# A change to a kernel

A Trainium2 kernel in raw Bass. Each change is traced through the code before it is run; then its result is given, and at the end why.

## The inputs

From the reference program:

~~~python
D_MODEL = 1024
BATCH = 1
SEQ = 256
DEPTH = 1
D_FF = 2816
F_GROUPS = 4
F_GROUP_CH = 128
F_WIDTH = F_GROUPS * F_GROUP_CH
DA_HEADS = 4
DA_HEAD_DIM = 64
DA_V_DIM = 2 * DA_HEAD_DIM
QK_WIDTH = DA_HEADS * 2 * DA_HEAD_DIM
V_WIDTH = DA_HEADS * DA_V_DIM
GATE_WIDTH = 2 * D_MODEL
IN_WIDTH = F_WIDTH + 2 * QK_WIDTH + V_WIDTH + GATE_WIDTH
REL_BUCKETS = 32
REL_MAX_DIST = 128
Q_BLOCK = 128
NORM_EPS = 1e-6
SUBLN_EPS = 1e-5
DEPTH_2 = 2
CHUNK = 64
N_A_LAYERS = DEPTH_2 // 2
N_B_LAYERS = DEPTH_2 - N_A_LAYERS
A_WIDTH = 2 * D_MODEL
A_GROUP_LEN = 128
A_HEAD_CH = 128
A_HEADS = A_WIDTH // A_HEAD_CH
B_HEAD_DIM = 64
B_HEADS = D_MODEL // B_HEAD_DIM
B_WIDTH = B_HEADS * B_HEAD_DIM
B_PREV_CHUNKS = 8
B_BAND = (B_PREV_CHUNKS + 1) * CHUNK
B_LEFT_PAD = B_PREV_CHUNKS * CHUNK
REL_CLIP = 256
N_REL = 2 * REL_CLIP + 1
EPS = 1e-6
NEG_INF = -1e30
_drawn_inputs = setup_inputs
def setup_inputs(seed=0):
    out = dict(first_inputs(seed))
    for name, value in second_inputs(seed + 1).items():
        if name != "x":
            out[name + "_2"] = value
    return out
def setup_inputs(seed=0):
    import zlib
    import numpy as np
    out = dict(_drawn_inputs(seed))
    spreads = {}
    factors = {'ffn1_norm': 4.879,
     'mix_norm': 2.947,
     'lambda_k1': 8.0,
     'lambda_q2': 8.0,
     'subln_g': 7.006,
     'ffn2_norm': 6.946,
     'a_norm_g_2': 3.753,
     'a_ln_g_2': 8.0,
     'a_ln_b_2': 8.0,
     'kv_norm_g_2': 8.0,
     'b_norm_g_2': 8.0,
     'final_norm_g_2': 2.843}
    for name, (base, spread) in spreads.items():
        noise = np.random.default_rng([zlib.crc32(name.encode()), seed]).standard_normal(out[name].shape)
        drawn = base * np.exp(spread * noise) if base else spread * noise
        out[name] = __import__('jax').numpy.asarray(drawn.astype(out[name].dtype))
    for name, factor in factors.items():
        out[name] = (out[name] * factor).astype(out[name].dtype)
    return out
~~~

## The kernel

This version passes the check below. Parts that the changes do not touch are left out, as marked.

~~~python
import itertools
from contextlib import ExitStack
import numpy as np
import concourse.bass as bass
from concourse import mybir
from concourse.alu_op_type import AluOpType as ALU
P = 128
TOK = 256
NT = TOK // P
D = 1024
KD = D // P
BC = 256
FF = 2816
NF = FF // BC
# ... lines 15 to 45 left out
NTH = {b: n for n, b in enumerate(BLOCKS)}
# ... lines 47 to 50 left out
for _n, _b in enumerate(BLOCKS):
# ... lines 52 to 63 left out
NTHW = {b: n for n, b in enumerate(WIDE)}
# ... lines 65 to 76 left out
def squares_done(g, t):
    return 2 * UNITS.index((g, t)) + 2
SEMS = {
# ... lines 80 to 93 left out
    "end_gain": "halves of the last gain in banks", "end_xg": "last norm: a half row of X times the gain",
    "end_row": "and times the power", "end_xq": "quarters of the last half row times the norm vector", "end_q": "and times the power", "end_var": "all but the last quarter row in its variance",
    "res": "half rows of X that took ACC", "ssq": "half rows squared", "var": "variances for GpSimd",
    "rsqrt": "powers by GpSimd", "xn": "half rows normalised", "xt_ps": "banks of transposed rows",
    "xt_hi": "their hi parts", "xt_lo": "their lo parts", "out_done": "output stored",
    "silu": "first gate (bank G) -> SA", "silu_first": "token tile 0 of the very first one", "h_first": "and of its h", "h_half": "first half of the last h of the first layer", "act_b": "second gate (bank U) -> SB", "h": "h in SBUF",
# ... lines 100 to 121 left out
    "a_xg": "half rows of X times the final norm's gain", "a_pair": "steps of the two norms' variances",
# ... lines 123 to 134 left out
def build(nc, T, out):
# ... lines 136 to 138 left out
    with ctx:
        KB = 1024
        cursor = [-(-nc.sbuf_base // 64) * 64]
        def at(name, cols, dt, offset):
            return nc.alloc_sbuf_tensor_at(name, [P, cols], dt, offset=offset)
# ... lines 144 to 147 left out
        def sb(name, cols, dt=f32):
            return at(name, cols, dt, region(4 * cols))
        RAW = [sb(f"raw{s}", KD * BC) for s in range(NRAW)]
        HI_ALL, LO_ALL = sb("hi", NHL * KD * BC, f32r), sb("lo", NHL * KD * BC, f32r)
        HI, LO = ([a[:, s * KD * BC:(s + 1) * KD * BC] for s in range(NHL)] for a in (HI_ALL, LO_ALL))
        X = sb("residual", NT * D)
        XN = sb("xn", NT * D)
        xn1 = cursor[0] - 4 * D
# ... lines 156 to 158 left out
        GAIN = [sb("gain0", D), sb("gain1", D)]
        G8, GC = GAIN[0][0:KD, 0:P], GAIN[0][:, 512:512 + KD]
        SA, SB, H = sb("stage_a", 512), sb("stage_b", 512), sb("h", 512)
# ... lines 162 to 164 left out
        ST = sb("stats", 112)
# ... lines 166 to 186 left out
        XTF, XTN = at("xT_first", NT * D, f32, r0 + 8 * KB), at("xT_normed", NT * D, f32, r0)
# ... lines 188 to 192 left out
        APAR = [at(f"ln_slices{b}", 3 * BC, f32, a0 + 3 * b * KB) for b in range(2)]
# ... lines 194 to 203 left out
        KT2, QT2 = SB, GAIN[0][:, 0:512]
# ... lines 205 to 208 left out
        S = {n: ctx.enter_context(nc.semaphore("s_" + n)) for n in SEMS}
# ... lines 210 to 214 left out
        def cols_of(w, j):
            return w.rearrange("(k p) c -> p k c", p=P)[:, :, bass.ts(j, BC)]
# ... lines 217 to 245 left out
        def load_half(sp, n, half):
            w, j = COLS[BLOCKS[n][:2]]
            rows = slice(4 * half, 4 * half + 4)
            sp.dma_start(v3(RAW[n][:, :], KD)[:, rows, :], cols_of(w, j + BLOCKS[n][2])[:, rows, :]).then_inc(
                full[n] if half else S[f"first{n}"], 16)
        def hi_half(act, half):
            act.wait_ge(*((full[1], LANDED[1]) if half else (S["first1"], 16)))
            c = slice(half * KD * BC // 2, (half + 1) * KD * BC // 2)
# ... lines 254 to 258 left out
        def lo_of_half(dve, half):
            dve.wait_ge(*((S["hi"], 2) if half else (S["hi_first"], 1)))
            c = slice(half * KD * BC // 2, (half + 1) * KD * BC // 2)
# ... lines 262 to 275 left out
        def lo_half(dve, n, half):
            if half == 0:
                dve.wait_ge(S["hi"], n + 1)
            c = slice(half * KD * BC // 2, (half + 1) * KD * BC // 2)
# ... lines 280 to 282 left out
        def load_x(engine, t, c):
            engine.dma_start(X[:, t * D + c * 512:t * D + (c + 1) * 512],
# ... lines 285 to 312 left out
        def wide_to_features(pe, b, banks, free, x=None):
# ... lines 314 to 327 left out
            of_hi(banks[0], slice(0, P), True)
            of_lo(banks[0], slice(0, P), False).then_inc(S["wide"], 1)
            pe.wait_ge(*free[1])
            of_lo(banks[1], slice(P, 2 * P), True)
            of_hi(banks[1], slice(P, 2 * P), False).then_inc(S["used"], 1)
        def summed(b, f):
            return S["wide_sum"], 2 * NTHW[b] + f + 1
        def to_tokens(pe, n, bank, x, tiles=range(NT), half_way=0, ks=range(KD)):
            wh, wl = v3(HI[n % NHL][:, :], KD), v3(LO[n % NHL][:, :], KD)
            for t in tiles:
                o = bank[:, t * BC:(t + 1) * BC]
# ... lines 339 to 364 left out
        def contract_part(pe, ph, i, t, halves=(0, 1), rs=range(2)):
# ... lines 366 to 368 left out
            for r in rs:
                hh, hl = (h[:, r * TOK + t * P:r * TOK + (t + 1) * P] for h in (xh, xl))
                for m, (a, w) in enumerate(((hh, wh), (hh, wl), (hl, wh))):
# ... lines 372 to 375 left out
        def contract_end(pe, half):
# ... lines 377 to 379 left out
            for r in range(2):
                hh, hl = (h[:, r * TOK + P:(r + 1) * TOK] for h in (xh, xl))
                for m, (a, w) in enumerate(((hh, wh), (hh, wl), (hl, wh))):
                    end = pe.matmul((R if half else ACC[3])[:, 0:BC], a, w[:, r, 512 + half * BC:512 + (half + 1) * BC],
# ... lines 384 to 410 left out
        def transposes_k(pe, t):
            for j, ks in enumerate(XK_PART):
                pe.wait_ge(S["xn"], rows_done(5, t, j // 2))
                for k in ks:
                    end = pe.transpose(xk_bank(t, k), XN[:, t * D + k * P:t * D + (k + 1) * P], IDENT[:, :])
# ... lines 416 to 420 left out
        def transposes(pe, q, t):
            g = q if q < 3 else q + 1
            for half in range(2):
                b = 2 * t + half
                pe.wait_ge(S["xn"], rows_done(g, t, half))
                for k in range(4):
                    c = t * D + (4 * half + k) * P
# ... lines 428 to 432 left out
        def first_block(pe, n, bank, t, ks):
            for k in ks:
                end = pe.matmul(bank[:, t * BC:(t + 1) * BC], XTF[:, t * D + k * P:t * D + (k + 1) * P],
                                v3(RAW[n][:, :], KD)[:, k, :], start=(k == 0), stop=(k == KD - 1))
            return end
        def x_transposes(pe, t, half):
            b = 2 * t + half
            pe.wait_ge(S[f"x_in{t}{half}"], 16)
            for k in range(4):
                c = t * D + (4 * half + k) * P
                end = pe.transpose(XBANK[b][:, k * P:(k + 1) * P], X[:, c:c + P], IDENT[:, :])
# ... lines 444 to 487 left out
        def pe_ffn(pe, ph, q, after=None):
            for i in range(NF):
# ... lines 490 to 506 left out
                else:
# ... lines 508 to 522 left out
                    if i == 1:
                        if ph == "ffn1":
                            pe.wait_ge(S["h_first"], 1)
                        for r in range(2):
                            for t in range(NT):
                                end = pe.transpose(M[:, r * TOK + t * P:r * TOK + (t + 1) * P],
                                                   H[:, t * BC + r * P:t * BC + (r + 1) * P], IDENT[:, :])
# ... lines 530 to 534 left out
                    else:
                        free = ([(S["res"], 8), (S["h"], H0[ph] + 1)] if i == 1 else [(S["h"], H0[ph] + 2)] * 2 if i == 2 else
# ... lines 537 to 546 left out
        def m_scores(pe, j):
# ... lines 548 to 553 left out
            for h in range(2):
                for qt in range(NT):
                    for s in range(2):
                        r = slice(s * DH, (s + 1) * DH)
# ... lines 558 to 562 left out
        def m_dft1(pe, j):
# ... lines 564 to 568 left out
            for t, bank in enumerate((M, R)):
# ... lines 570 to 574 left out
        def m_dft2(pe, j):
            pe.wait_ge(S["m_t1a"], 3 * (j + 1))
            pe.wait_ge(S["m_t1b"], 3 * (j + 1))
            for g in range(2):
                for c, o in enumerate((FTB[j][:, g * NCOS:(g + 1) * NCOS],
                                       FTB[j][:, 2 * NCOS + g * NSIN:2 * NCOS + (g + 1) * NSIN])):
                    for t in range(NT):
                        k = t * TOK + c * NCOS
                        end = pe.matmul(o, (SA, SB)[t][:, g * 256 + c * P:g * 256 + (c + 1) * P],
# ... lines 584 to 597 left out
        def m_pv(pe, j):
# ... lines 599 to 601 left out
            for qt in range(NT):
                for h in range(2):
                    for kt in range(2):
                        end = pe.matmul(PVB[j][:, (2 * qt + h) * P:(2 * qt + h + 1) * P],
                                        PT1[h][:, kt * TOK + qt * P:kt * TOK + (qt + 1) * P],
                                        V1[kt][:, j * BC + h * P:j * BC + (h + 1) * P], start=(kt == 0), stop=(kt == 1))
# ... lines 608 to 617 left out
        def pe_mixin(pe):
# ... lines 619 to 630 left out
            wide_to_features(pe, ("mixin", "k", 0), (U, ACC[2]), ((S["xt_lo"], 8), (S["res"], 4)))
# ... lines 632 to 693 left out
        def one_to_tokens(pe, n, bank, place, t, ks=range(KD)):
            wh, wl = v3(HI[n % NHL][:, :], KD), v3(LO[n % NHL][:, :], KD)
            o = bank[:, place * BC:(place + 1) * BC]
# ... lines 697 to 702 left out
        def pe_gmlp(pe):
# ... lines 704 to 708 left out
            pe.wait_ge(S["res"], 12)
# ... lines 710 to 724 left out
            def mix(i, bank):
# ... lines 726 to 730 left out
                for h in range(2):
                    w = WT[:, (2 * i + h) * P:(2 * i + h + 1) * P]
                    for g in range(NT):
                        end = pe.matmul(bank[:, h * TOK + g * P:h * TOK + (g + 1) * P],
                                        VL[i % 2][:, g * BC + h * P:g * BC + (h + 1) * P], w, start=True, stop=True)
# ... lines 736 to 774 left out
        def b_scores(pe, i):
            def tile1(bank, c, h):
                r, f = slice((h % 2) * DH, (h % 2 + 1) * DH), (h // 2) * TOK
                return pe.matmul(bank[:, c * TOK:(c + 1) * TOK], QT2[r, f + P:f + 2 * P], KT2[r, f:f + TOK],
                                 start=True, stop=True)
            def tile0(h):
                r, f = slice((h % 2) * DH, (h % 2 + 1) * DH), (h // 2) * TOK
# ... lines 782 to 793 left out
        def b_pT(pe, i):
            for bank in PT_ORDER[i]:
                pe.wait_ge(S["b_p"], 2 * i + 1 + (bank is R))
                if bank is R:
                    for h in range(4):
                        end = pe.transpose(R[:, h * P:(h + 1) * P], XN[:, D + h * P:D + (h + 1) * P], IDENT[:, :])
# ... lines 800 to 806 left out
        def v_of(i, kt, h):
            return V2[2 * (i // 2) + kt][:, (i % 2) * BC + h * DH:(i % 2) * BC + (h + 1) * DH]
# ... lines 809 to 879 left out
        def half_row(t, c):
            return slice(t * D + c * 512, t * D + (c + 1) * 512)
        def square(act, g, t, c):
            act.activation(SA[:, :] if (t, c) == (1, 0) else XN[:, half_row(t, c)], X[:, half_row(t, c)], ACT.Square,
                           scale=D ** -0.5,
                           accum_out=ST[:, 4 * g + 2 * t + c:4 * g + 2 * t + c + 1]).then_inc(S["ssq"], 1)
        def variance(dve, g, t):
            dve.wait_ge(S["ssq"], squares_done(g, t))
            c = RS_COL["norm", g, t][0]
            k = 4 * g + 2 * t
            dve.tensor_scalar(ST[:, c:c + 1], ST[:, k:k + 1], ST[:, k + 1:k + 2], 1e-6, ALU.add,
                              ALU.add).then_inc(S["var"], 1)
        def power(pool, what):
            c, w = RS_COL[what]
            pool.wait_ge(S["var"], RS_ORDER.index(what) + 1 + (what[0] == "pair"))
            pool.tensor_tensor(ST[:, c:c + w], ST[:, c:c + w], HALF[:, 0:w], ALU.pow).then_inc(S["rsqrt"], 1)
        def power_first(pool, t):
            pool.wait_ge(S["var"], RS_ORDER.index(("pair", t)) + 1)
            pool.tensor_tensor(ST[:, 104 + t:105 + t], ST[:, 38 + 2 * t:39 + 2 * t], HALF[:, 0:1],
                               ALU.pow).then_inc(S["rsqrt"], 1)
        def rows(dve, g, t, dst):
# ... lines 901 to 904 left out
            for n in range(2):
                dve.scalar_tensor_tensor(out=dst[:, half_row(t, n)], in0=X[:, half_row(t, n)], scalar=ST[:, c:c + 1],
                                         in1=GAIN[g % 2][:, n * 512:(n + 1) * 512], op0=ALU.mult,
                                         op1=ALU.mult).then_inc(S["xn"], 1)
        def add_acc(dve, t, c, scale):
            dve.scalar_tensor_tensor(out=X[:, half_row(t, c)], in0=ACC[2 * t + c][:, :], scalar=scale,
                                     in1=X[:, half_row(t, c)], op0=ALU.mult, op1=ALU.add).then_inc(S["res"], 1)
        def xt_dst(x, b):
            t, half = b // 2, b % 2
            return v3(x[:, :], KD)[:, 4 * half:4 * half + 4, t * P:(t + 1) * P]
        def xt_hi(act, q, x, b):
            act.wait_ge(S["xt_ps"], 4 * q + b + 1)
            act.activation(xt_dst(x[0], b), v3(xt_bank(q, b)[:, :], 4), ACT.Copy).then_inc(S["xt_hi"], 1)
        def xt_lo(dve, q, x, b):
            dve.wait_ge(S["xt_hi"], 4 * q + b + 1)
            dve.tensor_tensor(xt_dst(x[1], b), v3(xt_bank(q, b)[:, :], 4), xt_dst(x[0], b).bitcast(f32),
                              ALU.subtract).then_inc(S["xt_lo"], 1)
        CG = GAIN[1][:, 0:2 * KD]
        def gain_of(norm, k):
            return CG[:, KD * norm + k:KD * norm + k + 1]
        def xk_to(x, t, k):
            return v3(x[:, :], KD)[:, k, t * P:(t + 1) * P]
        def xk_hi(act, norm, t, j):
            act.wait_ge(S["xt_ps"], 16 + 3 * t + j + 1)
            act.wait_ge(S["gain1"], 16 * 3)
            if norm:
                act.wait_ge(S["xt_lo"], 16 + 2 * t + j // 2 + 1)
            for k in XK_PART[j]:
                end = act.activation(xk_to((XT if norm else XK)[0], t, k), xk_bank(t, k), ACT.Copy, scale=gain_of(norm, k))
            end.then_inc(S["xk_hi"], 1)
        def xk_lo(dve, norm, t, j):
            x = XT if norm else XK
            dve.wait_ge(S["xk_hi"], 6 * norm + 3 * t + j + 1)
            for k in XK_PART[j]:
                end = dve.scalar_tensor_tensor(out=xk_to(x[1], t, k), in0=xk_bank(t, k), scalar=gain_of(norm, k),
                                               in1=xk_to(x[0], t, k).bitcast(f32), op0=ALU.mult, op1=ALU.subtract)
            if j:
                end.then_inc(S["xt_lo"], 1)
        def rows_plain(dve, g, t):
            what = ("norm", g, t)
            c = RS_COL[what][0]
            dve.wait_ge(S["rsqrt"], RS_ORDER.index(what) + 1)
            for n in range(2):
                dve.tensor_scalar(XN[:, half_row(t, n)], X[:, half_row(t, n)], ST[:, c:c + 1], None,
                                  ALU.mult).then_inc(S["xn"], 1)
        def xf(b):
            return v3(XTF[:, b * 512:(b + 1) * 512], 4)
        def xt_first(dve, b):
            dve.wait_ge(S["xt_ps"], b + 1)
            dve.tensor_tensor(xf(b), v3(XBANK[b][:, :], 4), fbc(GC[:, 4 * (b % 2):4 * (b % 2) + 4], P),
                              ALU.mult).then_inc(S[f"xf{b}"], 1)
        def normed(b):
            return v3(XTN[:, b * 512:(b + 1) * 512], 4)
        def norm_first(dve, b):
            dve.wait_ge(S["rb"], b // 2 + 1)
            dve.wait_ge(S[f"xf{b}"], 1)
            dve.tensor_tensor(normed(b), xf(b), RB[b // 2].unsqueeze(1).broadcast_to([P, 4, P]), ALU.mult).then_inc(S["xn"], 1)
        def xt_hi_first(act, b):
            act.wait_ge(S["xn"], b + 1)
            act.activation(xt_dst(XT[0], b), normed(b), ACT.Copy).then_inc(S["xt_hi"], 1)
        def xt_lo_first(dve, b):
            dve.wait_ge(S["xt_hi"], b + 1)
            dve.tensor_tensor(xt_dst(XT[1], b), normed(b), xt_dst(XT[0], b).bitcast(f32), ALU.subtract).then_inc(S["xt_lo"], 1)
        def h_hi(act, ph, i):
            if ph == "chunk":
                if i > 1:
                    act.wait_ge(S["used"], NTH[ph, CONTRACT[ph], i - 2] + 1)
            elif 0 < i < COUNT[ph] - 1:
                act.wait_ge(S["used"], NTH[ph, CONTRACT[ph], i - 1] + 1)
            if ph in ("ffn1", "ffn2") and i == 0:
                act.wait_ge(S["hT"], 1 if ph == "ffn1" else 2)
                act.activation(HH[:, :], M[:, :], ACT.Copy).then_inc(S["hh"], 1)
                return
            act.wait_ge(S["h"], H0[ph] + i + 1)
            if (ph, i) == ("ffn1", NF - 1):
                act.wait_ge(S["h_half"], 1)
            act.activation(h_parts(ph, i)[0][:, :], H[:, :], ACT.Copy).then_inc(S["hh"], 1)
        LAST = D + 512
        def act_end(act):
            act.wait_ge(S["gain1"], 16 * 4)
            for c, bank in enumerate((G, U)):
                act.activation(bank[:, :], GAIN[1][:, c * 512:(c + 1) * 512], ACT.Copy).then_inc(S["end_gain"], 1)
            for t, c in ((0, 0), (0, 1), (1, 0)):
                act.wait_ge(S["res"], 16 + 2 * t + c + 1)
                square(act, 7, t, c)
            for n, k in enumerate((31, 108)):
                act.wait_ge(S["res"], 19 + n + 1)
                cols = slice(LAST + n * BC, LAST + (n + 1) * BC)
                act.activation(SB[:, n * BC:(n + 1) * BC], X[:, cols], ACT.Square, scale=D ** -0.5,
                               accum_out=ST[:, k:k + 1]).then_inc(S["ssq"], 1)
            k = RS_COL["norm", 7, 1][0]
            act.wait_ge(S["rsqrt"], RS_ORDER.index(("norm", 7, 1)) + 1)
            act.wait_ge(S["end_xg"], 1)
            o = XN[:, half_row(1, 0)]
            act.activation(o, o, ACT.Copy, scale=ST[:, k:k + 1]).then_inc(S["end_row"], 1)
            act.wait_ge(S["end_row"], 1)
            store(act, 1, 0)
        def act_turn_twice(act, r, g, n):
            for t in range(NT):
                for c in range(2):
                    act.wait_ge(S["res"], 4 * r + 2 * t + c + 1)
                    square(act, g, t, c)
                if t:
                    hi(act, n + 2)
                for j in range(3):
                    xk_hi(act, 0, t, j)
            for j in range(3):
                xk_hi(act, 1, 0, j)
            hi(act, n + 3)
            for j in range(3):
                xk_hi(act, 1, 1, j)
        def act_turn(act, r, g, q, x, n):
            hi(act, n + 1)
            if q == 4:
                act_turn_twice(act, r, g, n)
                return
            for t in range(NT):
                for c in range(2):
                    act.wait_ge(S["res"], 4 * r + 2 * t + c + 1)
                    square(act, g, t, c)
                hi(act, n + 2 + t)
                xt_hi(act, q, x, 2 * t)
                xt_hi(act, q, x, 2 * t + 1)
        def wide_act(act, b, banks, dst, f, scale=1.0):
            if f:
                act.wait_ge(S["used"], NTH[b] + 1)
            else:
                act.wait_ge(S["wide"], NTHW[b] + 1)
            act.activation(dst[:, f * TOK:(f + 1) * TOK], banks[f][:, TOK:512], ACT.Copy,
                           scale=scale).then_inc(S["wide_r"], 1)
        def act_ffn2(act):
            for i in range(1, NF):
                gate, up = ("ffn2", "gate", i), ("ffn2", "up", i)
                n = NTH[gate]
                hi(act, n + LEAD)
                act.wait_ge(S["h"], H0["ffn2"] + i)
                wide_act(act, gate, (G, U), WG, 0)
                wide_act(act, gate, (G, U), WG, 1)
                if i == 1:
                    h_hi(act, "ffn2", 0)
                hi(act, n + 1 + LEAD)
                act.wait_ge(*summed(gate, 1))
                act.activation(SA[:, :], WG[:, :], ACT.Silu).then_inc(S["silu"], 1)
                wide_act(act, up, up_banks(i), WU, 0)
                wide_act(act, up, up_banks(i), WU, 1)
                if i < NF - 1:
                    h_hi(act, "ffn2", i)
                    hi(act, n + 2 + LEAD)
            for half, (h, count, hh) in enumerate((("f_h", 1, "f_hh"), ("h", H0["ffn2"] + NF, "hh"))):
                c = slice(half * TOK, (half + 1) * TOK)
                act.wait_ge(S[h], count)
                act.activation(HH_LAST[:, c], H[:, c], ACT.Copy).then_inc(S[hh], 1)
        def wide_iteration_act(act, i):
            gate, up = ("ffn1", "gate", i), ("ffn1", "up", i)
            n = NTH[gate]
            hi(act, n + LEAD)
            act.wait_ge(S["h"], i)
            wide_act(act, gate, (G, U), SA, 0)
            bias_sign(act, step_at(i, 0))
            wide_act(act, gate, (G, U), SA, 1)
            hi(act, n + 1 + LEAD)
            act.wait_ge(*summed(gate, 1))
            act.activation(SA[:, :], SA[:, :], ACT.Silu).then_inc(S["silu"], 1)
            wide_act(act, up, (G, U), SB, 0)
            bias_sign(act, step_at(i, 1))
            wide_act(act, up, (G, U), SB, 1)
            hi(act, n + 2 + LEAD)
            bias_sign(act, step_at(i, 2))
            bias_sign(act, step_at(i, 3))
            h_hi(act, "ffn1", i)
        def act_ffn(act, ph):
            for i in range(NF if ph == "ffn1" else 1):
                n = NTH[ph, "gate", i]
# ... lines 1078 to 1085 left out
                if (ph, i) == ("ffn2", 0):
                    act.wait_ge(S["pair0"], PAIR0["ffn2"])
                    act.activation(SA[:, 0:BC], G[:, 0:BC], ACT.Silu).then_inc(S["pair_silu"], 1)
                    act.wait_ge(S["used"], n + 2)
                    act.activation(SA[:, BC:512], U[:, 0:BC], ACT.Silu).then_inc(S["silu"], 1)
# ... lines 1091 to 1097 left out
                else:
# ... lines 1099 to 1101 left out
                    else:
                        for t in range(NT):
                            c = slice(t * BC, (t + 1) * BC)
                            k = RS_COL["norm", 0, t][0]
                            act.activation(SA[:, c], G[:, c], ACT.Silu, scale=ST[:, k:k + 1]).then_inc(S[("silu_first", "silu")[t]], 1)
# ... lines 1107 to 1121 left out
        def m_softmax_act(act, j):
            for b in range(4):
                act.wait_ge(S["m_neg"], 2 * j + b // 2 + 1)
                for s in range(2):
                    o = XN[:, b * 512 + s * TOK:b * 512 + (s + 1) * TOK]
                    act.activation(o, o, ACT.Exp, bias=ST[:, 80 + 2 * b + s:81 + 2 * b + s],
                                   accum_out=ST[:, 88 + 2 * b + s:89 + 2 * b + s]).then_inc(S["m_exp"], 1)
        def t1_act(act, n):
            act.wait_ge(S["m_t1_ps"], n)
            for bank, dst, sem in ((M, SA, "m_t1a"), (R, SB, "m_t1b")):
# ... lines 1132 to 1134 left out
                for c, sign in enumerate((1.0, -1.0)):
                    act.activation(full[:, :, c, NCH:P], half[:, :, c, 63:0:-1], ACT.Copy, scale=sign).then_inc(S[sem], 1)
# ... lines 1137 to 1202 left out
        def act_gates(act):
# ... lines 1204 to 1207 left out
            def gate_b(i):
                act.wait_ge(*summed(("gates", "gb", i), 1))
                act.activation(SB[:, :], (SB if i else KT1)[:, :], ACT.Sigmoid).then_inc(S["act_b"], 1)
# ... lines 1211 to 1232 left out
            right("gb", 1, SB)
# ... lines 1234 to 1241 left out
            right("gb", 2, SB)
# ... lines 1243 to 1250 left out
            right("gb", 3, SB)
            hi(act, n + 16)
            gate_b(3)
            for half, (h, hh) in enumerate((("g_h", "g_hh"), ("h", "hh"))):
                c = slice(half * TOK, (half + 1) * TOK)
# ... lines 1256 to 1263 left out
        def act_pair(act, n):
            hi(act, n + 1)
            def square_to(m, src, k):
                if m > 1:
                    act.wait_ge(S["ssq"], 12 + m - 1)
                act.activation((SA, SB)[m % 2][:, :], src, ACT.Square, scale=D ** -0.5,
                               accum_out=ST[:, k:k + 1]).then_inc(S["ssq"], 1)
            def square_x(m, t, c):
                act.wait_ge(S["res"], 8 + 2 * t + c + 1)
                square_to(m, X[:, half_row(t, c)], 12 + 2 * t + c)
# ... lines 1274 to 1289 left out
        def act_gmlp(act):
# ... lines 1291 to 1309 left out
            def gelu(i):
                act.wait_ge(*summed(("gmlp", "u", i), 1))
                act.activation(SB[:, :], WU[:, :], ACT.Gelu_apprx_tanh).then_inc(S["act_b"], 1)
# ... lines 1313 to 1328 left out
            for i in range(2, 8):
# ... lines 1330 to 1339 left out
                if i < 7:
# ... lines 1341 to 1343 left out
                    act.activation(SB[:, :], WU[:, :], ACT.Gelu_apprx_tanh).then_inc(S["act_b"], 1)
# ... lines 1345 to 1348 left out
            act.activation(SB[:, 0:TOK], U[:, 0:TOK], ACT.Gelu_apprx_tanh).then_inc(S["last_u"], 1)
# ... lines 1350 to 1352 left out
            act.activation(SB[:, TOK:512], G[:, TOK:512], ACT.Gelu_apprx_tanh).then_inc(S["act_b"], 1)
            act.wait_ge(S["h"], H0["gmlp"] + 8)
            act.activation(HH_LAST[:, TOK:512], H[:, TOK:512], ACT.Copy).then_inc(S["hh"], 1)
        def act_chunk(act):
# ... lines 1357 to 1383 left out
            def exps(i):
                for c in range(8):
                    h = c % 4
                    o = XN[:, h * TOK:(h + 1) * TOK] if c < 4 else XN[:, D + h * P:D + (h + 1) * P]
                    if c % 4 == 0:
                        act.wait_ge(S["b_neg"], 2 * i + c // 4 + 1)
                    act.activation(o, o, ACT.Exp, bias=ST[:, 80 + c:81 + c],
                                   accum_out=ST[:, 88 + c:89 + c]).then_inc(S["b_exp"], 1)
            def p_t(i):
                if i:
                    act.wait_ge(S["b_pv"], i)
                for bank in PT_ORDER[i]:
                    if bank is not R:
                        two = slice(2, 4) if bank is U else slice(0, 2)
# ... lines 1398 to 1440 left out
            wide_q(3)
            p_t(2)
            warm(act, ACT.Silu)
            hi(act, n + 17)
            wide_z(2)
            z(2)
            warm(act, ACT.Exp)
            hi(act, n + 18)
            exps(3)
            wide_z(3)
            warm(act, ACT.Silu)
            z(3)
            hi(act, n + 19)
            h_hi(act, "chunk", 2)
            p_t(3)
            h_hi(act, "chunk", 3)
        def h_lo(dve, ph, i):
            dve.wait_ge(S["hh"], H0[ph] + i + 1)
            a, b = h_parts(ph, i)
            src = M if ph in ("ffn1", "ffn2") and i == 0 else H
            dve.tensor_tensor(b[:, :], src[:, :], a[:, :].bitcast(f32), ALU.subtract).then_inc(S["hl"], 1)
        def dve_turn(dve, r, g, q, ph, scale, x, n):
            def x_rows(t):
                if q == 4:
                    rows_plain(dve, g, t)
                else:
                    rows(dve, g, t, XN)
            def x_lo(t):
                if q == 4:
                    for j in range(3 if t else 2):
                        xk_lo(dve, 0, t, j)
                else:
                    xt_lo(dve, q, x, 2 * t)
                    xt_lo(dve, q, x, 2 * t + 1)
            lo_half(dve, n + 1, 0)
            for c in range(2):
                dve.wait_ge(S["acc_end"], 3 * r + c + 1)
                add_acc(dve, 0, c, scale)
            lo_half(dve, n + 1, 1)
            variance(dve, g, 0)
            x_rows(0)
            dve.wait_ge(S["acc_end"], 3 * r + 3)
            add_acc(dve, 1, 0, scale)
            x_lo(0)
            dve.wait_ge(S["used"], NTH[ph, CONTRACT[ph], COUNT[ph] - 1] + 1)
            add_acc(dve, 1, 1, scale)
            if q == 4:
                xk_lo(dve, 0, 0, 2)
            variance(dve, g, 1)
            x_rows(1)
            lo_half(dve, n + 2, 0)
            x_lo(1)
            lo_half(dve, n + 2, 1)
            if r < 3:
                lo(dve, n + 3)
        def dve_end(dve):
            for c in range(2):
                dve.wait_ge(S["acc_end"], 12 + c + 1)
                add_acc(dve, 0, c, 1.0)
            variance(dve, 7, 0)
            k = RS_COL["norm", 7, 0][0]
            dve.wait_ge(S["rsqrt"], RS_ORDER.index(("norm", 7, 0)) + 1)
            for c in range(2):
                dve.wait_ge(S["end_gain"], c + 1)
                dve.scalar_tensor_tensor(out=XN[:, half_row(0, c)], in0=(G, U)[c][:, :], scalar=ST[:, k:k + 1],
                                         in1=X[:, half_row(0, c)], op0=ALU.mult, op1=ALU.mult).then_inc(S["xn"], 1)
            dve.wait_ge(S["acc_end"], 12 + 3)
            add_acc(dve, 1, 0, 1.0)
            dve.wait_ge(S["acc_end"], 12 + 4)
            add_acc(dve, 1, 1, 1.0)
            dve.wait_ge(S["used"], NTH["chunk", "bout", 3] + 1)
            dve.wait_ge(S["res"], 16 + 4)
            o = X[:, LAST + BC:LAST + 2 * BC]
            dve.scalar_tensor_tensor(out=o, in0=R[:, 0:BC], scalar=1.0, in1=o, op0=ALU.mult, op1=ALU.add).then_inc(S["res"], 1)
            def quarter(q):
                return slice(LAST + q * BC, LAST + (q + 1) * BC)
            def times_last_gain(q):
                dve.tensor_tensor(XN[:, quarter(q)], U[:, q * BC:(q + 1) * BC], X[:, quarter(q)],
                                  ALU.mult).then_inc(S["end_xq"], 1)
            dve.wait_ge(S["ssq"], squares_done(7, 1))
# ... lines 1521 to 1529 stand in the diff
            for q in range(2):
                dve.wait_ge(S["end_xq"], q + 1)
                o = XN[:, quarter(q)]
                dve.tensor_scalar(o, o, ST[:, k:k + 1], None, ALU.mult).then_inc(S["end_q"], 1)
        def bias_prepare(dve):
            dve.wait_ge(S["bias_pos"], 64)
            kh, kl = POS[:, TOK:2 * TOK], POS[:, 2 * TOK:3 * TOK]
            q0 = 3 * TOK
            dve.tensor_scalar(kh, POS[:, 0:TOK], 12, None, ALU.arith_shift_right).then_inc(S["bias_rel"], 1)
            dve.tensor_scalar(kl, POS[:, 0:TOK], 4095, None, ALU.bitwise_and).then_inc(S["bias_rel"], 1)
            dve.tensor_scalar(POS[:, q0 + 2:q0 + 4], POS[:, q0:q0 + 2], 12, None,
                              ALU.arith_shift_right).then_inc(S["bias_rel"], 1)
            dve.tensor_scalar(POS[:, q0 + 4:q0 + 6], POS[:, q0:q0 + 2], 4095, None,
                              ALU.bitwise_and).then_inc(S["bias_rel"], 1)
            dve.wait_ge(S["bias_rel"], 4)
            dve.tensor_copy(ST[:, 96:100], POS[:, q0 + 2:q0 + 6]).then_inc(S["bias_rel"], 1)
            dve.wait_ge(S["bias_rel"], 5)
            for t in range(NT):
                dve.tensor_scalar(BTMP[:, t * TOK:(t + 1) * TOK], kh, ST[:, 96 + t:97 + t], 4096.0, ALU.subtract,
                                  ALU.mult).then_inc(S["bias_rel"], 1)
            dve.wait_ge(S["bias_rel"], 7)
            for t in range(NT):
                dve.scalar_tensor_tensor(out=REL[:, t * TOK:(t + 1) * TOK], in0=kl, scalar=ST[:, 98 + t:99 + t],
                                         in1=BTMP[:, t * TOK:(t + 1) * TOK], op0=ALU.subtract,
                                         op1=ALU.add).then_inc(S["bias_rel"], 1)
            rises = STAB[:, 0:4 * NSTEP]
            h4 = HEADS1
            n = len(N_FROM)
            low = RBI[:, 0:(n + 1) * h4]
            dve.tensor_tensor(v3(rises[:, 0:n * h4], n), v3(low[:, 0:n * h4], n)[:, ::-1, :],
                              v3(low[:, h4:], n)[:, ::-1, :], ALU.subtract).then_inc(S["bias_rel"], 1)
            dve.tensor_tensor(rises[:, n * h4:(n + 1) * h4], RBI[:, 17 * h4:18 * h4], RBI[:, 0:h4],
                              ALU.subtract).then_inc(S["bias_rel"], 1)
            dve.tensor_tensor(rises[:, (n + 1) * h4:NSTEP * h4], RBI[:, 18 * h4:32 * h4], RBI[:, 17 * h4:31 * h4],
                              ALU.subtract).then_inc(S["bias_rel"], 1)
            first, final = BUCKETS[0] * h4, BUCKETS[-1] * h4
            dve.tensor_tensor(BASE[:, :], RBI[:, first:first + h4], RBI[:, final:final + h4],
                              ALU.add).then_inc(S["bias_rel"], 1)
            dve.wait_ge(S["bias_rel"], 13)
            dve.tensor_scalar(rises, rises, 0.5, None, ALU.mult).then_inc(S["bias_rel"], 1)
            dve.tensor_scalar(BASE[:, :], BASE[:, :], 0.5, None, ALU.mult).then_inc(S["bias_rel"], 1)
        BIAS_REL = 15
        STEPS_OF = [0, 2, 3, 3, 4, 3, 4, 3, 4, 3, 1]
        assert sum(STEPS_OF) == NSTEP
        AFTER_LO = []
        for _i in range(NF):
            AFTER_LO += [NTH["ffn1", "gate", _i] + LEAD + min(place, 2) + 1 for place in range(STEPS_OF[_i])]
        def step_at(i, place):
            return sum(STEPS_OF[:i]) + place if place < STEPS_OF[i] else None
        B1_OF = B1[:, :].rearrange("p (t h k) -> p t h k", t=NT, h=HEADS1)
        def bias_sign(act, s):
            if s is None:
                return
            act.wait_ge(S["bias_rel"], BIAS_REL)
            if s >= 4:
                act.wait_ge(S["bias_dve"], 3 * (s - 3))
            act.activation(SGN[s % 4][:, :], REL[:, :], ACT.Sign,
                           bias=STAB[:, 4 * NSTEP + s:4 * NSTEP + s + 1]).then_inc(S["bias_sign"], 1)
            act.wait_ge(S["bias_sign"], s + 1)
            rise = STAB[:, 4 * s + 3:4 * s + 4]
            if s == 0:
                act.activation(B1_OF[:, :, 3, :], v3(SGN[0][:, :], NT), ACT.Identity, bias=BASE[:, 3:4],
                               scale=rise).then_inc(S["bias_prod"], 1)
            else:
                if s > 2:
                    act.wait_ge(S["bias_acc"], s - 2)
                act.activation(PROD[s % 2], SGN[s % 4][:, :], ACT.Copy, scale=rise).then_inc(S["bias_prod"], 1)
        def bias_out(act):
            act.wait_ge(S["bias_dve"], 3 * NSTEP)
            for h, bank in enumerate((M, R)):
                act.activation(B1_OF[:, :, h, :], v3(bank[:, :], NT), ACT.Copy).then_inc(S["bias_out"], 1)
        def bias_sum(dve, s):
            if s is None:
                return
            dve.wait_ge(S["bias_sign"], s + 1)
            if s:
                dve.wait_ge(S["bias_dve"], 3 * s)
            else:
                dve.wait_ge(S["hl"], 1)
            for h in range(3):
                rise = STAB[:, 4 * s + h:4 * s + h + 1]
                total = (v3(M[:, :], NT), v3(R[:, :], NT), B1_OF[:, :, 2, :])[h]
                if s == 0:
                    dve.tensor_scalar(total, v3(SGN[0][:, :], NT), rise, BASE[:, h:h + 1], ALU.mult,
                                      ALU.add).then_inc(S["bias_dve"], 1)
                else:
                    dve.scalar_tensor_tensor(out=total, in0=v3(SGN[s % 4][:, :], NT), scalar=rise, in1=total,
                                             op0=ALU.mult, op1=ALU.add).then_inc(S["bias_dve"], 1)
        LAM = 64
        def lambda_dve(dve):
# ... lines 1620 to 1624 left out
            for n in range(2):
                dve.tensor_reduce(ST[:, LAM + n:LAM + n + 1], LQ[:, 2 * n * DH:(2 * n + 1) * DH], AX.X,
                                  ALU.add).then_inc(S["lam"], 1)
# ... lines 1628 to 1631 left out
            dve.tensor_scalar(ST[:, LAM + 5:LAM + 6], ST[:, LAM + 4:LAM + 5], -LAMBDA_INIT, None,
                              ALU.add).then_inc(S["lam"], 1)
            dve.tensor_scalar(SUBG[:, :], SUBG[:, :], 1.0 - LAMBDA_INIT, None, ALU.mult).then_inc(S["lam"], 1)
        def wide_dve(dve, b, banks, dst, f):
            dve.wait_ge(S["wide_r"], 2 * NTHW[b] + f + 1)
            o = dst[:, f * TOK:(f + 1) * TOK]
            dve.tensor_tensor(o, banks[f][:, 0:TOK], o, ALU.add).then_inc(S["wide_sum"], 1)
        def wide_q(dve, b, banks, dst, f):
            dve.wait_ge(S["wide_r"], 2 * NTHW[b] + f + 1)
            o = dst[:, f * TOK:(f + 1) * TOK]
            dve.scalar_tensor_tensor(out=o, in0=banks[f][:, 0:TOK], scalar=DH ** -0.5, in1=o, op0=ALU.mult,
                                     op1=ALU.add).then_inc(S["wide_sum"], 1)
        def dve_ffn2(dve):
            def h_last(up):
                first, second = slice(0, TOK), slice(TOK, 512)
# ... lines 1647 to 1681 left out
        def wide_iteration_dve(dve, i):
# ... lines 1683 to 1689 left out
            wide_dve(dve, up, (G, U), SB, 0)
            bias_sum(dve, step_at(i, 1))
            wide_dve(dve, up, (G, U), SB, 1)
# ... lines 1693 to 1695 left out
            dve.tensor_tensor(H[:, :], SB[:, :], SA[:, :], ALU.mult).then_inc(S["h"], 1)
# ... lines 1697 to 1700 left out
        def dve_ffn(dve, ph):
            for i in range(NF if ph == "ffn1" else 1):
# ... lines 1703 to 1722 left out
                if (ph, i) == ("ffn2", 0):
                    dve.wait_ge(S["pair_silu"], 1)
                    dve.tensor_tensor(H[:, 0:BC], G[:, BC:512], SA[:, 0:BC], ALU.mult).then_inc(S["pair_h"], 1)
                    dve.wait_ge(S["silu"], H0[ph] + 1)
                    dve.tensor_tensor(H[:, BC:512], U[:, BC:512], SA[:, BC:512], ALU.mult).then_inc(S["h"], 1)
                else:
# ... lines 1729 to 1736 left out
                    else:
                        k = RS_COL["norm", 0, 0][0]
                        dve.wait_ge(S["silu_first"], 1)
                        dve.scalar_tensor_tensor(out=H[:, 0:BC], in0=U[:, 0:BC], scalar=ST[:, k:k + 1], in1=SA[:, 0:BC],
                                                 op0=ALU.mult, op1=ALU.mult).then_inc(S["h_first"], 1)
                        dve.tensor_tensor(H[:, BC:512], U[:, BC:512], SA[:, BC:512], ALU.mult).then_inc(S["h"], 1)
# ... lines 1743 to 1753 left out
        def m_softmax_dve(dve, j):
# ... lines 1755 to 1761 left out
            for h in range(2):
                sc = v3(XN[:, h * D:(h + 1) * D], 4)
                for st in range(2):
                    dve.wait_ge(S["m_s"], 4 * j + 2 * h + st + 1)
                    dve.tensor_tensor(sc[:, st::2, :], v3(ACC[2 * h + st][:, :], NT), B1_OF[:, :, 2 * j + h, :],
                                      ALU.add).then_inc(S["m_add"], 1)
                dve.wait_ge(S["m_add"], 4 * j + 2 * h + 2)
                mx = ST[:, 80 + 4 * h:84 + 4 * h]
                dve.tensor_reduce(mx, sc, AX.X, ALU.max).then_inc(S["m_max"], 1)
                dve.wait_ge(S["m_max"], 2 * j + h + 1)
                dve.tensor_scalar(mx, mx, -1.0, None, ALU.mult).then_inc(S["m_neg"], 1)
        def m_attn_dve(dve, j):
# ... lines 1774 to 1780 left out
            for b in range(4):
# ... lines 1782 to 1785 left out
                dve.scalar_tensor_tensor(out=e1, in0=e1, scalar=ST[:, 88 + 2 * b:89 + 2 * b], in1=e2, op0=ALU.mult,
                                         op1=ALU.add).then_inc(S["m_attn"], 1)
        def ft_add_dve(dve, j):
# ... lines 1789 to 1791 left out
            for o, s, sign in ((y[:, :, 1:128], sin, 1.0), (y[:, :, NCOS:TOK], sin_back, -1.0)):
                dve.scalar_tensor_tensor(out=o, in0=s, scalar=sign, in1=o, op0=ALU.mult, op1=ALU.add).then_inc(S["m_ft"], 1)
        def ft_lo_dve(dve, j):
            sl = slice(2 * j * TOK, 2 * (j + 1) * TOK)
            dve.wait_ge(S["m_ft_hi"], j + 1)
            dve.tensor_tensor(FT[1][:, sl], FTS[:, :], FT[0][:, sl].bitcast(f32), ALU.subtract).then_inc(S["m_ft_lo"], 1)
        def onorm_dve(dve, j):
# ... lines 1799 to 1806 left out
            dve.tensor_reduce(r, v3(OSQ[:, :], 4), AX.X, ALU.add).then_inc(S["m_ssq"], 1)
            dve.wait_ge(S["m_ssq"], j + 1)
            dve.tensor_scalar(r, r, 1.0 / VDIM1, 1e-5, ALU.mult, ALU.add).then_inc(S["var"], 1)
# ... lines 1810 to 1814 left out
        def oT_dve(dve, j):
            sl = slice(2 * j * TOK, 2 * (j + 1) * TOK)
# ... lines 1817 to 1852 left out
        def dve_gates(dve):
            n = NTH["gates", "ga", 0]
            def gated(i):
# ... lines 1856 to 1860 left out
                dve.tensor_tensor(SB[:, :], (U if i == 2 else R)[:, :], SB[:, :], ALU.mult).then_inc(S["gated_o"], 1)
# ... lines 1862 to 1864 left out
                dve.tensor_tensor(H[:, :], SA[:, :], SB[:, :], ALU.add).then_inc(S["h"], 1)
            def gated_last():
                first, second = slice(0, TOK), slice(TOK, 512)
# ... lines 1868 to 1872 left out
                dve.tensor_tensor(SB[:, first], R[:, first], SB[:, first], ALU.mult).then_inc(S["g_o"], 1)
# ... lines 1874 to 1876 left out
                dve.tensor_tensor(H[:, first], SA[:, first], SB[:, first], ALU.add).then_inc(S["g_h"], 1)
                dve.wait_ge(S["used"], NTH["gates", "yab", 3] + 1)
                dve.tensor_tensor(SB[:, second], G[:, second], SB[:, second], ALU.mult).then_inc(S["gated_o"], 1)
                dve.wait_ge(S["gated_o"], 4)
                dve.tensor_tensor(H[:, second], SA[:, second], SB[:, second], ALU.add).then_inc(S["h"], 1)
# ... lines 1882 to 1903 left out
            wide("gb", 1, SB)
# ... lines 1905 to 1911 left out
            wide("gb", 2, SB)
# ... lines 1913 to 1919 left out
            wide("gb", 3, SB)
# ... lines 1921 to 1923 left out
        def dve_pair(dve, n):
            def times_gain(t, c):
                dve.wait_ge(S["res"], 8 + 2 * t + c + 1)
                dve.wait_ge(S["gain1"], 16 * 2)
                dve.tensor_tensor(XN[:, half_row(t, c)], X[:, half_row(t, c)], GAIN[1][:, c * 512:(c + 1) * 512],
                                  ALU.mult).then_inc(S["a_xg"], 1)
            def variances(t):
                v1, v2 = ST[:, 38 + 2 * t:39 + 2 * t], ST[:, 39 + 2 * t:40 + 2 * t]
                x0, x1, g0 = (ST[:, k + 2 * t:k + 2 * t + 1] for k in (12, 13, 16))
                dve.wait_ge(S["ssq"], 12 + 4 * t + 3)
                dve.tensor_scalar(v1, x0, x1, 1e-6, ALU.add, ALU.add).then_inc(S["var"], 1)
                dve.wait_ge(S["var"], RS_ORDER.index(("pair", t)) + 1)
                dve.tensor_scalar(v2, v1, 1e-6, g0, ALU.mult, ALU.add).then_inc(S["a_pair"], 1)
            def last_sum(t):
                dve.wait_ge(S["a_pair"], t + 1)
                dve.wait_ge(S["ssq"], 12 + 4 * t + 4)
                dve.tensor_scalar(ST[:, 106 + t:107 + t], ST[:, 39 + 2 * t:40 + 2 * t], ST[:, 17 + 2 * t:18 + 2 * t], None,
                                  ALU.add).then_inc(S["var"], 1)
# ... lines 1942 to 1975 left out
            for t in range(NT):
                dve.wait_ge(S["rsqrt"], RS_ORDER.index(("first", t)) + 1)
                for c in range(2):
                    o = X[:, half_row(t, c)]
# ... lines 1980 to 1982 left out
        def dve_gmlp(dve):
# ... lines 1984 to 1988 left out
            def v_ln(i):
# ... lines 1990 to 1993 left out
                for t in range(NT):
                    dve.scalar_tensor_tensor(out=x[:, t * BC:(t + 1) * BC], in0=v3(VG[:, :], NT)[:, t, i * BC:(i + 1) * BC],
                                             scalar=ST[:, 70 + t:71 + t], in1=par[:, 0:BC], op0=ALU.add,
# ... lines 1997 to 1999 left out
                for t in range(NT):
                    dve.wait_ge(S["a_vg"], 2 * i + t + 1)
                    o = x[:, t * BC:(t + 1) * BC]
                    dve.scalar_tensor_tensor(out=o, in0=o, scalar=ST[:, 72 + t:73 + t], in1=par[:, BC:2 * BC],
                                             op0=ALU.mult, op1=ALU.add).then_inc(S["a_vs"], 1)
            def mixed(i, bank):
                dve.wait_ge(S["a_mix"], i + 1)
                m4, x4 = (v[:, :].rearrange("p (h g t) -> p h g t", h=2, g=NT) for v in (bank, MX))
                b_s = v3(APAR[i % 2][:, 2 * BC:3 * BC], 2).unsqueeze(2).broadcast_to([P, 2, NT, P])
                if i:
                    dve.wait_ge(S["h"], H0["gmlp"] + i)
                dve.tensor_tensor(x4, m4, b_s, ALU.add).then_inc(S["a_zu"], 1)
# ... lines 2012 to 2014 left out
            def gated(i):
# ... lines 2016 to 2018 left out
                dve.tensor_tensor(H[:, :], MX[:, :], SB[:, :], ALU.mult).then_inc(S["h"], 1)
            def gated_last():
# ... lines 2021 to 2023 left out
                dve.tensor_tensor(H[:, 0:TOK], MX[:, 0:TOK], SB[:, 0:TOK], ALU.mult).then_inc(S["last_h"], 1)
# ... lines 2025 to 2028 left out
                dve.tensor_tensor(H[:, TOK:512], MX[:, TOK:512], SB[:, TOK:512], ALU.mult).then_inc(S["h"], 1)
# ... lines 2030 to 2045 left out
            dve.tensor_scalar(ST[:, 72:74], mv[:, :, 1], 1e-6, None, ALU.add).then_inc(S["var"], 1)
# ... lines 2047 to 2093 left out
        def b_softmax(dve, i):
# ... lines 2095 to 2097 left out
            for n, bank in enumerate((G, U)):
                dve.wait_ge(S["b_s"], 4 * i + 2 + n)
                dve.tensor_tensor(v3(XN[:, 0:D], 4)[:, n::2, ::-1], v3(bank[:, :], 2)[:, :, ::-1], hb[:, n::2, :],
                                  ALU.add).then_inc(S["b_add"], 1)
            dve.wait_ge(S["b_add"], 3 * i + 2)
            dve.tensor_reduce(ST[:, 80:84], v3(XN[:, 0:D], 4), AX.X, ALU.max).then_inc(S["b_max"], 1)
# ... lines 2104 to 2106 left out
            dve.tensor_tensor(v3(XN[:, D:1536], 4)[:, :, ::-1], v3(R[:, :], 4)[:, :, ::-1], hb[:, :, 0:P],
                              ALU.add).then_inc(S["b_add"], 1)
            dve.wait_ge(S["b_add"], 3 * i + 3)
            dve.tensor_reduce(ST[:, 84:88], v3(XN[:, D:1536], 4), AX.X, ALU.max).then_inc(S["b_max"], 1)
            dve.wait_ge(S["b_max"], 2 * i + 2)
            dve.tensor_scalar(ST[:, 84:88], ST[:, 84:88], -1.0, None, ALU.mult).then_inc(S["b_neg"], 1)
        def b_probs(dve, i):
# ... lines 2114 to 2116 left out
            for o, c, w in ((XN[:, 0:D], 88, TOK), (XN[:, D:1536], 92, P)):
# ... lines 2118 to 2196 left out
        def pool_bias(pool):
            for s in range(1, NSTEP):
# ... lines 2199 to 2202 left out
                pool.tensor_tensor(B1_OF[:, :, 3, :], B1_OF[:, :, 3, :], v3(PROD[s % 2], NT), ALU.add).then_inc(S["bias_acc"], 1)
# ... lines 2204 to 2214 left out
        def store_quarter(engine, q):
            rows_out = out[0].rearrange("(t p) (n c) -> t n p c", p=P, n=4)
            engine.dma_start(rows_out[1, 2 + q], XN[:, LAST + q * BC:LAST + (q + 1) * BC]).then_inc(S["out_done"], 16)
        block = ctx.enter_context(nc.Block())
        @block.sync
        def _(sp):
# ... lines 2221 to 2237 left out
            for n in range(LEAD + 1, NB):
                b = BLOCKS[n - LEAD]
                if b == ("ffn1", "gate", 3):
                    load_gain(sp, 1)
                    for m, name in enumerate(("lambda_q1", "lambda_k1", "lambda_q2", "lambda_k2")):
# ... lines 2243 to 2266 left out
        def _(pool):
# ... lines 2268 to 2282 left out
            pool.wait_ge(S["res"], 12)
# ... lines 2284 to 2291 left out
            pool.wait_ge(S["res"], 16)
# ... lines 2293 to 2295 left out
            pool.wait_ge(S["res"], 16 + 3)
            pool.wait_ge(S["gain1"], 16 * 4)
            pool.tensor_tensor(XN[:, half_row(1, 0)], X[:, half_row(1, 0)], GAIN[1][:, 0:512], ALU.mult).then_inc(S["end_xg"], 1)
            power(pool, ("norm", 7, 1))
        @block.scalar
        def _(act):
# ... lines 2302 to 2304 left out
            warm(act, ACT.Square)
# ... lines 2306 to 2369 left out
def kernel(**inputs):
# ... lines 2371 to 2381 left out
    parts = [arrays.pop(name).reshape(AW // BC, BC) for name in ("a_ln_g_2", "a_ln_b_2", "a_b_s_2")]
# ... lines 2383 to 2389 left out
    out = nc.dram_tensor("out", (1, TOK, D), mybir.dt.float32, kind="ExternalOutput").ap()
# ... lines 2391 to 2393 left out
~~~

## The check

Each version is built for the chip and then run in the instruction-level simulator with its race detector on. The run must end, and the outputs must be finite and agree with the reference within bounds. A version can fail by a data race, a semaphore race, a deadlock, NaN or inf, wrong values, a read of memory that it has not written, or a refusal by the build. The simulator fills memory that was never written with NaN and refuses most reads of bytes that still belong to an earlier tile.

## Change 1, to the kernel above

~~~diff
--- before.py
+++ after.py
@@ -1521,9 +1521,10 @@
             dve.tensor_scalar(ST[:, 109:110], ST[:, 30:31], ST[:, 31:32], 1e-6, ALU.add, ALU.add).then_inc(S["end_var"], 1)
             times_last_gain(0)
             dve.wait_ge(S["end_var"], 1)
-            dve.wait_ge(S["ssq"], squares_done(7, 1) + 1)
             k = RS_COL["norm", 7, 1][0]
-            dve.tensor_scalar(ST[:, k:k + 1], ST[:, 109:110], ST[:, 108:109], None, ALU.add).then_inc(S["var"], 1)
+            dve.wait_ge(S["res"], 16 + 5)
+            o = X[:, quarter(1)]
+            dve.tensor_tensor_reduce(SB[:, BC:2 * BC], o, o, 1.0 / D, ST[:, 109:110], ALU.mult, ALU.add, ST[:, k:k + 1]).then_inc(S["var"], 1)
             dve.wait_ge(S["res"], 16 + 5)
             times_last_gain(1)
             dve.wait_ge(S["rsqrt"], RS_ORDER.index(("norm", 7, 1)) + 1)
~~~

### Trace

1. There is one hunk, in `dve_end`.
 - It drops the DVE wait `dve.wait_ge(S["ssq"], squares_done(7, 1) + 1)`.
 - It drops the `tensor_scalar` that added `ST[:, 108:109]` to `ST[:, 109:110]` and wrote `ST[:, k:k + 1]`.
 - It adds `dve.wait_ge(S["res"], 16 + 5)` and names `o = X[:, quarter(1)]`.
 - It adds a `tensor_tensor_reduce` that reads `o` twice, writes `SB[:, BC:2 * BC]`, starts from `ST[:, 109:110]`, accumulates into `ST[:, k:k + 1]` and increments `var` by one.
 - No line of `act_end` changes.

2. Ranges. `LAST` is 1024 + 512 = 1536 and `BC` is 256, so `quarter(1)` is columns 1792 to 2048 of `X`. The new output is `SB` columns 256 to 512 of the 512 that `sb("stage_b", 512)` allocates, so it is in bounds. Both tensor inputs are the same SBUF slice, so their start quadrants agree, and the hazard the Trainium skill describes for two SBUF inputs in different quadrants is absent. Argument order of the call: output, two inputs, scale 1/D, starting scalar, two operators, accumulator. The builder's signature is not printed, so only plausibility can be noted.

3. Is the value right? The old sum was `ST[30] + ST[31] + 1e-6`, held in column 109, plus column 108, which ACT fills with the sum of (x·D^-0.5)² over quarter 1. The new one is column 109 plus the sum of x·x/D over the same quarter. These are equal up to rounding, so the arithmetic is not the fault.

4. Are the new instruction's inputs ready? Column 109 is written by the `end_var` instruction, and `dve.wait_ge(S["end_var"], 1)` closes that read. `X[:, quarter(1)]` is last written by the DVE add of `R`, whose increment takes `res` from 20 to 21; the new wait for 21 covers it. The Trainium skill warns that a DVE read after a DVE write needs a semaphore even on one engine, and this wait supplies it.

5. Semaphore counts. The removed instruction gave `var` one increment and the new one gives one, so `power(pool, ("norm", 7, 1))` still meets its target, and `rsqrt` follows. `ssq` still receives ACT's last increment, now waited for by nobody in the printed lines. There is no hang here.

6. Who else touches `SB[:, 256:512]` at this time? In `act_end` the loop `for n, k in enumerate((31, 108))` remains.
 - n = 0: waits `res` ≥ 20, writes `SB[:, 0:256]` and column 31, increments `ssq` to `squares_done(7, 1)`.
 - n = 1: waits `res` ≥ 21, writes `SB[:, 256:512]` and column 108, increments `ssq` to `squares_done(7, 1) + 1`.
 So ACT's n = 1 square writes exactly the bytes that the new DVE instruction writes.

7. Does any line order those two writes? DVE, before the new write, waits `ssq` ≥ `squares_done(7, 1)`, which ACT's n = 0 square meets; then `end_var` ≥ 1, its own; then `res` ≥ 21, its own. None of these implies that n = 1 has finished. The only wait that did was `squares_done(7, 1) + 1`, which the hunk removes. In the other direction, ACT's n = 1 square waits only for `res` ≥ 21, which DVE raised before issuing the new instruction; ACT's later `rsqrt` wait comes after the square in the queue. Neither order is enforced. The Trainium skill's overview states that the engines run in parallel and synchronize only through semaphores, so both streams may write columns 256 to 512 at once: a write-write race.

8. Does it matter that both write scratch? The DVE instruction squares and scales by 1/D, ACT squares after D^-0.5, so the stored numbers are nearly the same and neither is read afterwards in the printed lines. The results therefore stay right, but the race detector judges accesses to the same bytes without ordering, so harmless contents do not close it.

9. Remaining places. Column 108 is now written only by ACT and read by nobody printed. `ST[:, k:k + 1]` keeps its single writer before `power`. The second, repeated `res` wait is redundant. `times_last_gain(1)` only reads `X[:, quarter(1)]`, as do ACT's square and the new instruction, so those overlap safely.

10. Weighing. The values, counts and operand ranges hold. What fails is the unordered pair on `SB[:, 256:512]`: ACT's surviving n = 1 square against the new DVE output, with the separating `ssq` wait removed. No printed semaphore orders it on any schedule, so the forecast is a data race; a refusal of the new call by the builder is a smaller possibility.

Verdict before the run: it fails with a data race (chance of passing: 6 in 100).

### Result

The version failed with a data race.

~~~text
RaceCondition: Single-core race (core 0)
WRITE(stage_b_63) without proper synchronization with prior op WRITE(stage_b_63) which is Activation instruction #656, but this WRITE is only synchronized with Activation instructions through #655.
Prior Instruction I-2168 : ACT Activation wait:S[s_res]>=21 out=[dt.float32@stage_b_63_set+256:[[512, 128], [1, 256]], dt.float32@stats_69_set+108:[[112, 128], [1, 1]]] in=[dt.float32@residual_55_set+1792:[[2048, 128], [1, 256]], 0, 0.03125, 0] func=ActivationFunctionType.Square  update:S[s_ssq]++1
Current Instruction I-3815 : DVE TENSOR_TENSOR_REDUCE wait:S[s_res]>=21 out=[dt.float32@stage_b_63_set+256:[[512, 128], [1, 256]], dt.float32@stats_69_set+47:[[112, 128], [1, 1]]] in=[dt.float32@residual_55_set+1792:[[2048, 128], [1, 256]], dt.float32@residual_55_set+1792:[[2048, 128], [1, 256]], dt.float32@stats_69_set+109:[[112, 128], [1, 1]], 0.0009765625] isa_opcode=174 verify=True op_name=TENSOR_TENSOR_REDUCE rd1_en=True subdim=0 shape=CustomDveShape.TTSS imm2=0.0 row=1 perf_max=0 stateful=False 
~~~

## Trying a fix

Steps 6 and 7 found this fault: Activation #656 is the surviving n = 1 square on stage_b+256, while the DVE TENSOR_TENSOR_REDUCE is ordered only through #655, the n = 0 square. The DVE now supplies that sum, so the redundant ACT square should go.

~~~diff
--- before.py
+++ after.py
@@ -988,5 +988,5 @@
                 act.wait_ge(S["res"], 16 + 2 * t + c + 1)
                 square(act, 7, t, c)
-            for n, k in enumerate((31, 108)):
+            for n, k in enumerate((31,)):
                 act.wait_ge(S["res"], 19 + n + 1)
                 cols = slice(LAST + n * BC, LAST + (n + 1) * BC)
~~~

With the n = 1 pass gone, the DVE is the only writer of `SB[:, 256:512]` here, and its `ssq` wait covers the n = 0 square. `ssq` ends one lower, but no printed wait needs that increment; column 108 has no printed reader. The `used` wait in `dve_end` orders the DVE behind PE's last block. The remaining risks are a left-out wait on `ssq` and the seed or scale semantics of `tensor_tensor_reduce`. Chance of passing: 88 in 100.

The patched version passed the check.

The run confirms that the build, the race detector and the value check accept the kernel with one square of the last quarter row; it was not run on a chip. The patch cures the fault: it removes the competing write, adds no wait and keeps the DVE reduction. It gives up only ACT's duplicate square and its `ssq` increment. The second `dve.wait_ge(S["res"], 16 + 5)` is redundant and could go too. A left-out `ssq` wait, if there is one, did not stop the run.

## Why change 1 failed

The deciding rule is the one that step 7 applies: engines are ordered only through semaphores, so two writers of the same bytes on different engines need a wait, or a chain of waits, between them. In the passing kernel DVE wrote nothing to `SB` there, and `dve.wait_ge(S["ssq"], squares_done(7, 1) + 1)` guarded its read of column 108.

On a chip (not run) no printed line reads those `SB` columns or column 108 afterwards, and the sum goes to a separate column. By the printed code the output is unharmed and only the checker objects.

The trace in hindsight. The forecast was right, by the true cause. Steps 6 and 7 decided it, and they hold. Recounted: `res` goes 17, 18, 19, 20, 21 through `dve_end`; 0.03125 squared is 0.0009765625, the scale in the message. The doubt in step 2 about the argument order is settled: the message shows the output at +256, the start value at column 109 and the sum in column 47, and the patched version's values passed. The build accepted the call, which answers the refusal that step 10 kept open. Step 8's harmless contents rest on printed lines only.

To carry over. When a reduction moves to another engine, check whether the old engine's instruction still writes the same scratch bytes, and whether a dropped wait was the only one that ordered the two writes.
